# A change to a kernel

A Trainium2 kernel in Tile for eight cores. Each change is traced through the code before it is run; then its result is given, and at the end why.

## The inputs

From the reference program:

~~~python
D_MODEL = 1024
BATCH = 1
SEQ = 1024
DEPTH = 1
N_MIXERS = 2
N_HGRN_LAYERS = (DEPTH + N_MIXERS - 1) // N_MIXERS
N_ATTN_LAYERS = (DEPTH - 1 + N_MIXERS - 1) // N_MIXERS
HGRN_HEAD_DIM = 128
HGRN_HEADS = D_MODEL // HGRN_HEAD_DIM
HGRN_CHUNK = 64
ATTN_HEADS = 16
ATTN_HEAD_DIM = D_MODEL // ATTN_HEADS
DILATED_GROUPS = ((128, 1), (512, 4), (2048, 16))
N_GROUPS = len(DILATED_GROUPS)
ATTN_BLOCK = 128
MLP_HIDDEN = 4 * D_MODEL
NORM_EPS = 1e-6
kernel_name = "hybrid_hgrn2_dilated_attn_trunk"
_drawn_inputs = setup_float32
def setup_float32(seed: int = 0) -> dict:
    key = jax.random.key(0)
    ks = jax.random.split(key, 13)
    nrm = lambda k, shape: jax.random.normal(k, shape, jnp.float32)
    d = D_MODEL
    return {
        "x": nrm(ks[0], (BATCH, SEQ, d)),
        "norm_mix": 1.0 + 0.02 * nrm(ks[1], (DEPTH, d)),
        "norm_mlp": 1.0 + 0.02 * nrm(ks[2], (DEPTH, d)),
        "norm_final": 1.0 + 0.02 * nrm(ks[3], (d,)),
        "hgrn_w_in": nrm(ks[4], (N_HGRN_LAYERS, d, 4 * d)) * d ** -0.5,
        "hgrn_lower_bound": 0.5 * nrm(ks[5], (N_HGRN_LAYERS, d)),
        "hgrn_out_norm": 1.0 + 0.02 * nrm(ks[6], (N_HGRN_LAYERS, d)),
        "hgrn_w_out": nrm(ks[7], (N_HGRN_LAYERS, d, d)) * d ** -0.5,
        "attn_w_qkv": nrm(ks[8], (N_ATTN_LAYERS, d, N_GROUPS * 3 * d)) * d ** -0.5,
        "attn_w_out": nrm(ks[9], (N_ATTN_LAYERS, d, d)) * d ** -0.5,
        "mlp_w1": nrm(ks[10], (DEPTH, d, MLP_HIDDEN)) * d ** -0.5,
        "mlp_w2": nrm(ks[11], (DEPTH, MLP_HIDDEN, d)) * MLP_HIDDEN ** -0.5,
    }
def setup_float32(seed=0):
    import zlib
    import numpy as np
    out = dict(_drawn_inputs(seed))
    spreads = {}
    factors = {'norm_mix': 3.256, 'norm_mlp': 10.342, 'norm_final': 9.034, 'hgrn_out_norm': 4.951}
    for name, (base, spread) in spreads.items():
        noise = np.random.default_rng([zlib.crc32(name.encode()), seed]).standard_normal(out[name].shape)
        drawn = base * np.exp(spread * noise) if base else spread * noise
        out[name] = __import__('jax').numpy.asarray(drawn.astype(out[name].dtype))
    for name, factor in factors.items():
        out[name] = (out[name] * factor).astype(out[name].dtype)
    return out
def setup_inputs():
    return {k: jnp.asarray(v).astype(jnp.bfloat16) for k, v in setup_float32(0).items()}
~~~

## The kernel

This version passes the check below.

~~~python
import numpy as np
import ml_dtypes
import concourse.bass as bass
import concourse.tile as tile
from concourse import mybir
F32 = mybir.dt.float32
BF16 = mybir.dt.bfloat16
U8 = mybir.dt.uint8
ACT = mybir.ActivationFunctionType
ALU = mybir.AluOpType
GROUPS = [list(range(8))]
EPS = 1e-6
D = 1024
NL = 6
PE = mybir.EngineType.PE
SP = mybir.EngineType.SP
def input_shard_spec():
    return {}
def _consts():
    ident = np.eye(128, dtype=np.float32).astype(ml_dtypes.bfloat16)
    m = np.zeros((128, NL, 32), dtype=np.uint8)
    s = np.arange(32)[:, None]
    t = np.arange(32)[None, :]
    one = np.zeros((NL, 32, 32), dtype=np.uint8)
    one[0] = s == t
    for l in range(5):
        one[l + 1] = ((s >> (l + 1)) == (t >> (l + 1))) & (((t >> l) & 1) == 1) & (((s >> l) & 1) == 0)
    for j in range(4):
        m[32 * j:32 * j + 32] = one.transpose(1, 0, 2)
    return ident, m
def kernel(tc: tile.TileContext, ins: dict, outs: list) -> None:
    nc = tc.nc
    x = ins["x"]
    w_in = ins["hgrn_w_in"]
    w_out = ins["hgrn_w_out"]
    w1 = ins["mlp_w1"]
    w2 = ins["mlp_w2"]
    out = outs[0]
    SYNC = mybir.DependencyInfo(mybir.DependencyClass.Sync, mybir.DependencyReason.DATA)
    ident_np, mask_np = _consts()
    ident_d = nc.inline_tensor(ident_np, name="ident_c")
    mask_d = nc.inline_tensor(mask_np.reshape(128, NL * 32), name="mask_c")
    W2A = 12
    with tc.sbuf_pool(name="wts", bufs=1) as wts, tc.sbuf_pool(name="keep", bufs=1) as keep, \
            tc.psum_pool(name="ps", bufs=1) as ps, tc.manual_schedule():
        w1_sb = wts.tile([128, 8, 4096], BF16, name="w1_sb")
        w2_sb = wts.tile([128, W2A, 1024], BF16, name="w2_sb")
        wo_sb = wts.tile([128, 8, 1024], BF16, name="wo_sb")
        ident = keep.tile([128, 128], BF16, name="ident")
        masks = keep.tile([128, NL, 32], U8, name="masks")
        g_mix = keep.tile([128, 8], BF16, name="g_mix")
        g_mixf = keep.tile([128, 8], F32, name="g_mixf")
        g_mlp = keep.tile([128, 8], BF16, name="g_mlp")
        g_on = keep.tile([128, 8], BF16, name="g_on")
        g_fin = keep.tile([128, 1024], BF16, name="g_fin")
        nhalf = keep.tile([128, 8], F32, name="nhalf")
        rstd = keep.tile([128, 8], F32, name="rstd")
        ss = keep.tile([128, 8], F32, name="ss")
        st = keep.tile([128, 8], F32, name="st")
        og = [keep.tile([128, 4, 128], BF16, name=f"og{h}") for h in range(2)]
        ogx = [keep.tile([128, 4, 128], BF16, name=f"ogx{h}") for h in range(2)]
        xown = keep.tile([128, 1024], BF16, name="xown")
        xoT = keep.tile([128, 8, 128], BF16, name="xoT")
        x1T = keep.tile([128, 8, 128], BF16, name="x1T")
        x1g = keep.tile([128, 8, 128], BF16, name="x1g")
        a = keep.tile([128, 32, 128], BF16, name="a")
        fall = keep.tile([128, 8, 1024], BF16, name="fall")
        zeros = keep.tile([128, 512], BF16, name="zeros")
        nc.vector.memset(zeros[:], 0.0)
        nc.scalar.preload_act_table(ACT.Sigmoid)
        nc.vector.memset(nhalf[:], -0.5)
        nc.scalar.dma_start(out=ident[:], in_=ident_d[:, :])
        chain = []
        def load(eng, o, i, depth=None):
            ins_ = eng.dma_start(out=o, in_=i)
            if depth is not None and len(chain) >= depth:
                tc.add_manual_dep(ins_.ins, chain[-depth].name, SYNC)
            chain.append(ins_.ins)
        with tc.collective(replica_groups=GROUPS, shared_outs=[ogx[0][:], ogx[1][:]], sems=2) as cc:
            with tc.sbuf_pool(name="ph1", bufs=1) as ph1, tc.sbuf_pool(name="hp", bufs=2) as hp:
                win_sb = ph1.tile([128, 8, 4, 128], BF16, name="win_sb")
                xT = ph1.tile([128, 8, 1024], BF16, name="xT")
                xts = [fall[:, c, :] for c in range(8)]
                V = ph1.tile([128, 8, 128], BF16, name="V")
                gs = ph1.tile([128, 8, 128], BF16, name="gs")
                S32 = ph1.tile([128, 128], F32, name="S32")
                def load_w(j):
                    load(nc.sync, win_sb[:, :, j, :],
                         w_in[0, :, bass.ds(pid * 128 + j * 1024, 128)].rearrange("(k p) n -> p k n", p=128))
                for c in range(4):
                    load(nc.sync, xts[c], x[0, c * 128:(c + 1) * 128, :])
                pid = nc.sync.partition_id()
                load_w(1)
                with nc.allow_non_contiguous_dma(reason="small gains"):
                    load(nc.sync, g_mix[:], ins["norm_mix"][0, :].rearrange("(k p) -> p k", p=128))
                load_w(0)
                for c in range(4, 8):
                    load(nc.sync, xts[c], x[0, c * 128:(c + 1) * 128, :])
                load(nc.sync, masks[:].rearrange("p a b -> p (a b)"), mask_d[:, :])
                load_w(2)
                load_w(3)
                load(nc.sync, xown[:], x[0].rearrange("(c r p) d -> c r p d", c=8, r=8)[:, bass.ds(pid, 1), :, :])
                with nc.allow_non_contiguous_dma(reason="small gains"):
                    load(nc.sync, g_on[:], ins["hgrn_out_norm"][0, :].rearrange("(k p) -> p k", p=128))
                    load(nc.sync, g_mlp[:], ins["norm_mlp"][0, :].rearrange("(k p) -> p k", p=128))
                for i in range(4):
                    load(nc.sync, wo_sb[:, 2 * i:2 * i + 2, :],
                         w_out[0, i * 256:(i + 1) * 256, :].rearrange("(h p) n -> p h n", p=128), 3)
                for i in range(16):
                    load(nc.sync, w1_sb[:, :, i * 256:(i + 1) * 256],
                         w1[0, :, i * 256:(i + 1) * 256].rearrange("(k p) n -> p k n", p=128), 3)
                load(nc.sync, g_fin[:], ins["norm_final"][:].unsqueeze(0).to_broadcast([128, 1024]))
                for i in range(W2A // 2):
                    load(nc.sync, w2_sb[:, 2 * i:2 * i + 2, :],
                         w2[0, i * 256:(i + 1) * 256, :].rearrange("(m p) n -> p m n", p=128), 3)
                def scale_w(j, eng, k0=0, k1=8):
                    eng.tensor_tensor(out=win_sb[:, k0:k1, j, :], in0=win_sb[:, k0:k1, j, :],
                                      in1=g_mix[:, k0:k1].unsqueeze(2).to_broadcast([128, k1 - k0, 128]), op=ALU.mult)
                def warm(n):
                    wps = ps.tile([128, 512], F32, name="ig", bufs=2)
                    for _ in range(n):
                        nc.tensor.matmul(wps[:], zeros[:, 0:128], zeros[:], start=True, stop=True)
                def sq(c, eng):
                    junk = ph1.tile([128, 1024], BF16, name="junk", bufs=1)
                    if eng == "act":
                        nc.scalar.activation(out=junk[:], in_=xts[c], func=ACT.Square, accum_out=ss[:, c:c + 1])
                    else:
                        nc.vector.scalar_tensor_tensor(out=junk[:], in0=xts[c], scalar=1.0, in1=xts[c], op0=ALU.mult,
                                                       op1=ALU.mult, accum_out=ss[:, c:c + 1])
                def rs(c):
                    nc.gpsimd.tensor_scalar(out=rstd[:, c:c + 1], in0=ss[:, c:c + 1], scalar1=1.0 / D, scalar2=EPS,
                                            op0=ALU.mult, op1=ALU.add)
                    nc.gpsimd.tensor_tensor(out=rstd[:, c:c + 1], in0=rstd[:, c:c + 1], in1=nhalf[:, 0:1], op=ALU.pow)
                def sc(c):
                    nc.vector.tensor_scalar(out=xts[c], in0=xts[c], scalar1=rstd[:, c:c + 1], scalar2=None, op0=ALU.mult)
                tps = {}
                def tr(c):
                    tps[c] = ps.tile([128, 8, 128], BF16, name="tp", bufs=2)
                    for k in range(8):
                        nc.tensor.transpose(tps[c][:, k, :], fall[:, c, k * 128:(k + 1) * 128], ident[:])
                def ev(c, eng):
                    if eng == "act":
                        nc.scalar.copy(out=xT[:, :, c * 128:(c + 1) * 128], in_=tps[c][:])
                    else:
                        nc.vector.tensor_copy(out=xT[:, :, c * 128:(c + 1) * 128], in_=tps[c][:])
                class Half:
                    pass
                def start(h):
                    H = Half()
                    H.h = h
                    H.cs = slice(h * 512, (h + 1) * 512)
                    H.F = [hp.tile([128, 512 >> l], F32, name=f"F{l}") for l in range(8)]
                    H.kB = hp.tile([128, 512], BF16, name="kB")
                    H.qs = hp.tile([128, 512], BF16, name="qs")
                    H.qA = hp.tile([128, 512], BF16, name="qA")
                    H.P32 = hp.tile([128, 4, 32], BF16, name="P32")
                    H.PT = hp.tile([128, 4, 128], BF16, name="PT")
                    nc.gpsimd.memset(H.P32[:], 0.0)
                    nc.gpsimd.memset(H.PT[:], 0.0)
                    return H
                def proj_f(H, u, n=4):
                    if u == 0:
                        H.fT = ps.tile([128, 512], F32, name="qf", bufs=2)
                    for k in range(u * 8 // n, (u + 1) * 8 // n):
                        nc.tensor.matmul(H.fT[:], win_sb[:, k, 1, :], xT[:, k, H.cs], start=(k == 0), stop=(k == 7))
                    if u == n - 1:
                        nc.scalar.activation(out=H.F[0][:], in_=H.fT[:], func=ACT.Sigmoid)
                        nc.scalar.activation(out=H.kB[:], in_=H.fT[:], func=ACT.Sigmoid, scale=-1.0)
                def proj_q(H, u, n=4):
                    if u == 0:
                        H.qT = ps.tile([128, 512], F32, name="qf", bufs=2)
                    for k in range(u * 8 // n, (u + 1) * 8 // n):
                        nc.tensor.matmul(H.qT[:], win_sb[:, k, 0, :], xT[:, k, H.cs], start=(k == 0), stop=(k == 7))
                    if u == n - 1:
                        sq = ph1.tile([128, 512], F32, name="sq")
                        nc.scalar.activation(out=sq[:], in_=H.qT[:], func=ACT.Sigmoid)
                        nc.vector.scalar_tensor_tensor(out=H.qs[:], in0=H.qT[:], scalar=128.0 ** -0.5, in1=sq[:],
                                                       op0=ALU.mult, op1=ALU.mult)
                        nc.vector.tensor_tensor(out=H.qA[:], in0=H.qs[:], in1=H.F[0][:], op=ALU.mult)
                igs = {}
                def proj_ig(c, u):
                    if u == 0:
                        igs[c] = ps.tile([128, 256], F32, name="ig", bufs=2)
                    ig = igs[c]
                    for k in range(4 * u, 4 * u + 4):
                        nc.tensor.matmul(ig[:], xT[:, k, c * 128:(c + 1) * 128],
                                         win_sb[:, k, 2:4, :].rearrange("p a b -> p (a b)"),
                                         start=(k == 0), stop=(k == 7))
                    if u == 1:
                        sg = hp.tile([128, 128], F32, name="sg")
                        nc.scalar.copy(out=V[:, c, :], in_=ig[:, 0:128])
                        nc.scalar.activation(out=sg[:], in_=ig[:, 128:256], func=ACT.Sigmoid)
                        nc.vector.tensor_tensor(out=gs[:, c, :], in0=ig[:, 128:256], in1=sg[:], op=ALU.mult)
                def ftree(H, l):
                    pr = H.F[l][:].rearrange("p (n two) -> p n two", two=2)
                    nc.vector.tensor_tensor(out=H.F[l + 1][:], in0=pr[:, :, 0], in1=pr[:, :, 1], op=ALU.mult)
                def upd(H, l):
                    w = 1 << l
                    n = 512 // (2 * w)
                    qv = H.qA[:].rearrange("p (n two w) -> p n two w", two=2, w=w)
                    kv = H.kB[:].rearrange("p (n two w) -> p n two w", two=2, w=w)
                    fv = H.F[l][:].rearrange("p (n two) -> p n two", two=2)
                    f0 = fv[:, :, 0:1].to_broadcast([128, n, w])
                    f1 = fv[:, :, 1:2].to_broadcast([128, n, w])
                    nc.vector.tensor_tensor(out=qv[:, :, 1, :], in0=qv[:, :, 1, :], in1=f0, op=ALU.mult)
                    nc.gpsimd.tensor_tensor(out=kv[:, :, 0, :], in0=kv[:, :, 0, :], in1=f1, op=ALU.mult)
                def level(H, lv):
                    qA, kB, PT = H.qA, H.kB, H.PT
                    if lv <= 5:
                        qq = H.qs if lv == 0 else qA
                        S = ps.tile([128, 4, 32], F32, name="S", bufs=2)
                        for c in range(4):
                            for j in range(4):
                                o = c * 128 + 32 * j
                                nc.tensor.matmul(S[32 * j:32 * j + 32, c, :], kB[:, o:o + 32], qq[:, o:o + 32],
                                                 start=True, stop=True)
                        if lv > 0:
                            upd(H, lv - 1)
                        nc.vector.copy_predicated(H.P32[:], masks[:, lv:lv + 1, :].to_broadcast([128, 4, 32]), S[:])
                        ftree(H, lv)
                    elif lv == 6:
                        S5 = ps.tile([128, 4, 32], F32, name="S", bufs=2)
                        for c in range(4):
                            for jj in range(2):
                                o = c * 128 + 64 * jj
                                nc.tensor.matmul(S5[64 * jj:64 * jj + 32, c, :], kB[:, o:o + 32], qA[:, o + 32:o + 64],
                                                 start=True, stop=True)
                        upd(H, 5)
                        ftree(H, 6)
                        for jj in range(2):
                            nc.scalar.copy(out=PT[64 * jj:64 * jj + 32, :, 64 * jj + 32:64 * jj + 64],
                                           in_=S5[64 * jj:64 * jj + 32, :, :])
                        for j in range(4):
                            nc.vector.tensor_copy(out=PT[32 * j:32 * j + 32, :, 32 * j:32 * j + 32],
                                                  in_=H.P32[32 * j:32 * j + 32, :, :])
                    else:
                        S6 = ps.tile([128, 4, 64], F32, name="S", bufs=2)
                        for c in range(4):
                            o = c * 128
                            nc.tensor.matmul(S6[0:64, c, :], kB[:, o:o + 64], qA[:, o + 64:o + 128], start=True, stop=True)
                        upd(H, 6)
                        nc.scalar.copy(out=PT[0:64, :, 64:128], in_=S6[0:64, :, :])
                state = {"bf": None}
                def finish_a(H):
                    kt_ps = ps.tile([128, 4, 128], BF16, name="S", bufs=2)
                    for c in range(4):
                        nc.tensor.transpose(kt_ps[:, c, :], H.kB[:, c * 128:(c + 1) * 128], ident[:])
                    H.kT = hp.tile([128, 4, 128], BF16, name="kT")
                    nc.scalar.copy(out=H.kT[:], in_=kt_ps[:])
                def finish_b(H):
                    h = H.h
                    H.U = ps.tile([128, 4, 128], F32, name="S", bufs=2)
                    for c in range(4 if h == 0 else 3):
                        nc.tensor.matmul(H.U[:, c, :], H.kT[:, c, :], V[:, 4 * h + c, :], start=True, stop=True)
                    H.O = ps.tile([128, 4, 128], F32, name="S", bufs=2)
                    H.so = hp.tile([128, 4], F32, name="so")
                    H.ro = hp.tile([128, 4], F32, name="ro")
                    H.sb = [state["bf"]]
                def chain_s(H, c):
                    if H.h == 1 and c == 3:
                        return
                    if H.sb[c] is None:
                        nc.vector.tensor_copy(out=S32[:], in_=H.U[:, c, :])
                    else:
                        nc.vector.scalar_tensor_tensor(out=S32[:], in0=S32[:], scalar=H.F[7][:, c:c + 1], in1=H.U[:, c, :],
                                                       op0=ALU.mult, op1=ALU.add)
                    sbf = hp.tile([128, 128], BF16, name="sbf", bufs=4)
                    nc.vector.tensor_copy(out=sbf[:], in_=S32[:])
                    H.sb.append(sbf)
                    state["bf"] = sbf
                def out_o(H, c):
                    first = H.sb[c] is None
                    nc.tensor.matmul(H.O[:, c, :], H.PT[:, c, :], V[:, 4 * H.h + c, :], start=True, stop=first)
                    if not first:
                        nc.tensor.matmul(H.O[:, c, :], H.qA[:, c * 128:(c + 1) * 128], H.sb[c][:], start=False, stop=True)
                    junk2 = hp.tile([128, 128], BF16, name="junk2")
                    nc.scalar.activation(out=junk2[:], in_=H.O[:, c, :], func=ACT.Square, accum_out=H.so[:, c:c + 1])
                    nc.gpsimd.tensor_scalar(out=H.ro[:, c:c + 1], in0=H.so[:, c:c + 1], scalar1=1.0 / 128, scalar2=EPS,
                                            op0=ALU.mult, op1=ALU.add)
                    nc.gpsimd.tensor_tensor(out=H.ro[:, c:c + 1], in0=H.ro[:, c:c + 1], in1=nhalf[:, 0:1], op=ALU.pow)
                def out_g(H, c):
                    nc.vector.scalar_tensor_tensor(out=og[H.h][:, c, :], in0=H.O[:, c, :], scalar=H.ro[:, c:c + 1],
                                                   in1=gs[:, 4 * H.h + c, :], op0=ALU.mult, op1=ALU.mult)
                def finish_c(H):
                    out_o(H, 0)
                    chain_s(H, 0)
                    out_o(H, 1)
                    chain_s(H, 1)
                    out_g(H, 0)
                    out_o(H, 2)
                    chain_s(H, 2)
                    out_g(H, 1)
                    out_o(H, 3)
                    out_g(H, 2)
                    out_g(H, 3)
                def send(h):
                    return cc.remote_dma_broadcast_einops(
                        ogx[h][:].rearrange("p a b -> p (a b)"), og[h][:].rearrange("p a b -> p (a b)"),
                        remote_sem=cc.sems[h], rearrange="R (S p) f -> S (R p) f")
                def arrive(h, inc):
                    cc.wait_inc(cc.sems[h], inc, acquire=[ogx[h][:]])
                def own_T():
                    tpx = ps.tile([128, 8, 128], BF16, name="tp", bufs=2)
                    for k in range(8):
                        nc.tensor.transpose(tpx[:, k, :], xown[:, k * 128:(k + 1) * 128], ident[:])
                    nc.scalar.copy(out=xoT[:], in_=tpx[:])
                def mix_a(h):
                    hs = slice(64 * h, 64 * h + 64)
                    tpo = ps.tile([128, 4, 8, 16], BF16, name="tp", bufs=2)
                    for c in range(4):
                        nc.tensor.transpose(tpo[:, c, :, :].rearrange("p a b -> p (a b)"), ogx[h][:, c, :], ident[:])
                    oT = keep.tile([128, 8, 4, 16], BF16, name="oT", bufs=2)
                    nc.vector.tensor_tensor(out=oT[:], in0=tpo[:].rearrange("p c h t -> p h c t"),
                                            in1=g_on[:].unsqueeze(2).unsqueeze(3).to_broadcast([128, 8, 4, 16]), op=ALU.mult)
                    mx = ps.tile([128, 8, 64], F32, name="tp", bufs=2)
                    for d in range(8):
                        for hh in range(8):
                            nc.tensor.matmul(mx[:, d, :], wo_sb[:, hh, d * 128:(d + 1) * 128],
                                             oT[:, hh, :, :].rearrange("p a b -> p (a b)"), start=(hh == 0), stop=(hh == 7))
                        if d % 4 == 3:
                            ds = slice(d - 3, d + 1)
                            nc.vector.tensor_tensor(out=x1T[:, ds, hs], in0=mx[:, ds, :], in1=xoT[:, ds, hs], op=ALU.add)
                            nc.vector.tensor_tensor(out=x1g[:, ds, hs], in0=x1T[:, ds, hs],
                                                    in1=g_mlp[:, ds].unsqueeze(2).to_broadcast([128, 4, 64]), op=ALU.mult)
                def mlp1(h, g):
                    hs = slice(64 * h, 64 * h + 64)
                    hps = ps.tile([128, 8, 64], F32, name="qf", bufs=2)
                    for m in range(8):
                        mm = 8 * g + m
                        for k in range(8):
                            nc.tensor.matmul(hps[:, m, :], w1_sb[:, k, mm * 128:(mm + 1) * 128], x1g[:, k, hs],
                                             start=(k == 0), stop=(k == 7))
                    r = keep.tile([128, 8, 64], F32, name="r", bufs=2)
                    nc.scalar.activation(out=r[:], in_=hps[:], func=ACT.Relu)
                    nc.vector.tensor_tensor(out=a[:, 8 * g:8 * g + 8, hs], in0=r[:], in1=r[:], op=ALU.mult)
                A = start(0)
                B = start(1)
                warm(9)
                for c in range(4):
                    sq(c, "act")
                    rs(c)
                sc(0)
                tr(0)
                warm(1)
                sc(1)
                tr(1)
                warm(1)
                ev(0, "dve")
                sc(2)
                tr(2)
                warm(1)
                ev(1, "act")
                sc(3)
                tr(3)
                warm(1)
                ev(2, "dve")
                ev(3, "dve")
                scale_w(1, nc.vector)
                scale_w(0, nc.gpsimd)
                for c in (4, 5, 6):
                    sq(c, "act")
                    rs(c)
                    sc(c)
                proj_f(A, 0, 1)
                sq(7, "dve")
                rs(7)
                proj_q(A, 0, 1)
                tr(4)
                tr(5)
                ev(4, "act")
                sc(7)
                tr(6)
                ev(5, "dve")
                tr(7)
                scale_w(2, nc.gpsimd)
                level(A, 0)
                ev(6, "act")
                ev(7, "act")
                proj_f(B, 0)
                proj_f(B, 1)
                level(A, 1)
                proj_f(B, 2)
                proj_f(B, 3)
                level(A, 2)
                scale_w(3, nc.vector, 0, 4)
                proj_q(B, 0)
                proj_q(B, 1)
                level(A, 3)
                scale_w(3, nc.vector, 4, 8)
                proj_q(B, 2)
                proj_q(B, 3)
                level(A, 4)
                proj_ig(0, 0)
                proj_ig(0, 1)
                level(A, 5)
                proj_ig(1, 0)
                proj_ig(1, 1)
                level(A, 6)
                level(B, 0)
                proj_ig(2, 0)
                level(A, 7)
                proj_ig(2, 1)
                level(B, 1)
                finish_a(A)
                proj_ig(3, 0)
                proj_ig(3, 1)
                level(B, 2)
                finish_b(A)
                finish_c(A)
                chain_s(A, 3)
                inc = send(0)
                proj_ig(4, 0)
                level(B, 3)
                proj_ig(4, 1)
                level(B, 4)
                proj_ig(5, 0)
                proj_ig(5, 1)
                level(B, 5)
                proj_ig(6, 0)
                proj_ig(6, 1)
                level(B, 6)
                proj_ig(7, 0)
                proj_ig(7, 1)
                level(B, 7)
                own_T()
                finish_a(B)
                finish_b(B)
                finish_c(B)
                arrive(0, inc)
                inc = send(1)
                mix_a(0)
                for g in range(4):
                    mlp1(0, g)
                arrive(1, inc)
        with tc.sbuf_pool(name="ph2", bufs=1) as ph2:
            w2b = ph2.tile([128, 32 - W2A, 1024], BF16, name="w2b")
            for i in range((32 - W2A) // 2):
                load(nc.sync, w2b[:, 2 * i:2 * i + 2, :],
                     w2[0, (W2A + 2 * i) * 128:(W2A + 2 * i + 2) * 128, :].rearrange("(m p) n -> p m n", p=128), 3)
            mix_a(1)
            gather = tc.collective(replica_groups=GROUPS, shared_outs=[fall[:]], sems=1)
            cc = gather.__enter__()
            for g in range(4):
                mlp1(1, g)
            x1p = ps.tile([128, 1024], BF16, name="tp", bufs=2)
            for k in range(8):
                nc.tensor.transpose(x1p[:, k * 128:(k + 1) * 128], x1T[:, k, :], ident[:])
            x1 = ph2.tile([128, 1024], F32, name="x1")
            nc.scalar.copy(out=x1[:], in_=x1p[:])
            junk3 = ph2.tile([128, 1024], BF16, name="junk3")
            nc.scalar.activation(out=junk3[:], in_=x1[:], func=ACT.Square, accum_out=st[:, 0:1])
            nc.gpsimd.tensor_scalar(out=st[:, 1:2], in0=st[:, 0:1], scalar1=1.0 / D, scalar2=EPS, op0=ALU.mult, op1=ALU.add)
            nc.vector.reciprocal(out=st[:, 2:3], in_=st[:, 1:2])
            x2 = ph2.tile([128, 1024], F32, name="x2")
            fin = ph2.tile([128, 1024], BF16, name="fin")
            y = [ps.tile([128, 512], F32, name="ig", bufs=2) for n in range(2)]
            for m in range(32):
                for n in range(2):
                    sl = slice(n * 512, (n + 1) * 512)
                    nc.tensor.matmul(y[n][:], a[:, m, :], w2_sb[:, m, sl] if m < W2A else w2b[:, m - W2A, sl],
                                     start=(m == 0), stop=(m == 31))
            for n in range(2):
                sl = slice(n * 512, (n + 1) * 512)
                nc.vector.scalar_tensor_tensor(out=x2[:, sl], in0=y[n][:], scalar=st[:, 2:3], in1=x1[:, sl],
                                               op0=ALU.mult, op1=ALU.add)
                junk4 = ph2.tile([128, 512], BF16, name="junk4")
                nc.scalar.activation(out=junk4[:], in_=x2[:, sl], func=ACT.Square, accum_out=st[:, 3 + n:4 + n])
            nc.vector.tensor_tensor(out=st[:, 5:6], in0=st[:, 3:4], in1=st[:, 4:5], op=ALU.add)
            nc.gpsimd.tensor_scalar(out=st[:, 6:7], in0=st[:, 5:6], scalar1=1.0 / D, scalar2=EPS, op0=ALU.mult, op1=ALU.add)
            nc.gpsimd.tensor_tensor(out=st[:, 7:8], in0=st[:, 6:7], in1=nhalf[:, 0:1], op=ALU.pow)
            nc.vector.scalar_tensor_tensor(out=fin[:], in0=x2[:], scalar=st[:, 7:8], in1=g_fin[:], op0=ALU.mult, op1=ALU.mult)
            inc = cc.remote_dma_broadcast_einops(fall[:], fin[:], remote_sem=cc.sems[0], repeat="R p f -> S p R f")
            cc.wait_inc(cc.sems[0], inc, acquire=[fall[:]])
            gather.__exit__(None, None, None)
            ov = out[0].rearrange("(c r p) d -> r c p d", c=8, r=8)
            for r8 in range(8):
                nc.sync.dma_start(out=ov[r8], in_=fall[:, r8, :])
~~~

## The check

Each version is built for the chip and then run in the instruction-level simulator with its race detector on. The run must end, and the outputs must be finite and agree with the reference within bounds. A version can fail by a data race, a semaphore race, a deadlock, NaN or inf, wrong values, a read of memory that it has not written, or a refusal by the build. The simulator fills memory that was never written with NaN and refuses most reads of bytes that still belong to an earlier tile. Tile gives a tile its slot at its first write; tiles of one tag take their slots in the order in which the code first writes them, while other ready work may be reordered; a deadlock over slots is found when the kernel is built.

## Change 1, to the kernel above

~~~diff
--- before.py
+++ after.py
@@ -355,60 +355,70 @@
                 warm(1)
                 ev(2, "dve")
                 ev(3, "dve")
-                scale_w(1, nc.vector)
-                scale_w(0, nc.gpsimd)
+                scale_w(1, nc.gpsimd)
+                scale_w(0, nc.vector)
                 for c in (4, 5, 6):
                     sq(c, "act")
                     rs(c)
                     sc(c)
                 proj_f(A, 0, 1)
-                sq(7, "dve")
+                proj_q(A, 0, 1)
+                sq(7, "act")
                 rs(7)
-                proj_q(A, 0, 1)
                 tr(4)
                 tr(5)
+                scale_w(2, nc.gpsimd)
+                level(A, 0)
                 ev(4, "act")
                 sc(7)
+                ev(5, "dve")
                 tr(6)
-                ev(5, "dve")
+                ev(6, "act")
+                level(A, 1)
                 tr(7)
-                scale_w(2, nc.gpsimd)
-                level(A, 0)
-                ev(6, "act")
-                ev(7, "act")
+                ev(7, "dve")
+                level(A, 2)
+                scale_w(3, nc.vector, 0, 4)
                 proj_f(B, 0)
                 proj_f(B, 1)
-                level(A, 1)
+                level(A, 3)
+                scale_w(3, nc.vector, 4, 8)
                 proj_f(B, 2)
                 proj_f(B, 3)
-                level(A, 2)
-                scale_w(3, nc.vector, 0, 4)
+                level(A, 4)
+                proj_ig(0, 0)
                 proj_q(B, 0)
                 proj_q(B, 1)
-                level(A, 3)
-                scale_w(3, nc.vector, 4, 8)
+                level(A, 5)
                 proj_q(B, 2)
                 proj_q(B, 3)
-                level(A, 4)
-                proj_ig(0, 0)
                 proj_ig(0, 1)
-                level(A, 5)
+                level(A, 6)
                 proj_ig(1, 0)
                 proj_ig(1, 1)
-                level(A, 6)
-                level(B, 0)
+                level(A, 7)
                 proj_ig(2, 0)
-                level(A, 7)
                 proj_ig(2, 1)
-                level(B, 1)
                 finish_a(A)
                 proj_ig(3, 0)
                 proj_ig(3, 1)
+                level(B, 0)
+                finish_b(A)
+                out_o(A, 0)
+                chain_s(A, 0)
+                out_o(A, 1)
+                chain_s(A, 1)
+                level(B, 1)
+                out_g(A, 0)
+                out_o(A, 2)
+                chain_s(A, 2)
+                out_g(A, 1)
+                out_o(A, 3)
+                out_g(A, 2)
+                out_g(A, 3)
+                inc = send(0)
+                chain_s(A, 3)
                 level(B, 2)
-                finish_b(A)
-                finish_c(A)
-                chain_s(A, 3)
-                inc = send(0)
                 proj_ig(4, 0)
                 level(B, 3)
                 proj_ig(4, 1)
@@ -425,8 +435,8 @@
                 own_T()
                 finish_a(B)
                 finish_b(B)
+                arrive(0, inc)
                 finish_c(B)
-                arrive(0, inc)
                 inc = send(1)
                 mix_a(0)
                 for g in range(4):
~~~

### Trace

1. The diff, hunk by hunk.
   - `scale_w(1, ...)` and `scale_w(0, ...)` swap engines (win_sb slices j=1 and j=0, SBUF).
   - `proj_q(A, 0, 1)` moves above `sq(7)`, and `sq(7)` goes from "dve" to "act" (tags qf, sq, junk; ss column 7).
   - `scale_w(2)` and `level(A, 0)` move up; `ev(5)`, `tr(6)`, `ev(6)`, `level(A, 1)`, `tr(7)`, `ev(7, "dve")` are interleaved (tags tp and S, xT).
   - Levels A 2 to 7 move earlier relative to `proj_f(B)`, `proj_q(B)` and `proj_ig` (tags S, qf, ig).
   - `level(B, 0)` now follows `finish_a(A)`. `finish_c(A)` is inlined, with `level(B, 1)` placed after `chain_s(A, 1)`. `send(0)` comes before `chain_s(A, 3)`, and `level(B, 2)` after it (tag S, bufs=2; og[0]; S32).
   - `arrive(0, inc)` moves ahead of `finish_c(B)` (cc.sems[0], ogx[0]).

2. Engine swap of `scale_w`. Both calls are `tensor_tensor` on bf16 in SBUF; neither operand is in PSUM, so GpSimd is legal. `proj_f(A)` reads j=1 and `proj_q(A)` reads j=0, both later in the code, so Tile's RAW edges cover them. Closed.

3. `sq(7, "act")`. The act branch writes all of `junk` and `ss[:, 7:8]` through `accum_out`; `rs(7)` follows, then `sc(7)`, then `tr(7)`. The row x chunk 7 is read before `sc(7)` scales it. Closed.

4. Tag tp, two slots. Can `tr(6)` find a slot? Tiles 4 and 5 hold both; `ev(4)` and `ev(5)` both stand ahead of `tr(6)`. `tr(7)` takes the slot of tile 5, read by `ev(5)`. Tiles 2 and 3 were evacuated before `tr(4)`. All of xT columns 512 to 1023 are written by `ev(4)` to `ev(7)` before `proj_f(B, 0)`. Closed.

5. Tag qf, two slots; in the changed part: fT(A), qT(A), fT(B), qT(B). The readers of fT(A) are the two sigmoids in `proj_f(A, 0, 1)`, and those of qT(A) lie in `proj_q(A, 0, 1)`, all before `proj_f(B, 0)`. Is fT(B) complete before `proj_q(B, 0)`? `proj_f(B, 3)` precedes it. Closed.

6. Tag ig, two slots. `proj_ig(0, 0)` is now opened before `proj_q(B, 0)` and closed at `proj_ig(0, 1)`, with only igs[0] open. It reads win_sb slices 2 and 3 for k 0 to 3; `scale_w(2)`, `scale_w(3, ..., 0, 4)` and `scale_w(3, ..., 4, 8)` all stand before it. Accumulation of ig stays in its own bank, qT in another tile. Closed.

7. Tag S up to `finish_a(A)`. `level(A, 0)` needs kB, qs, qA and F[0] of A, written by `proj_f(A)` and `proj_q(A)` above it. Each level writes one S tile and reads it within the same call, so levels 0 to 7 are tiles 1 to 8. `finish_a(A)` writes `kt_ps`, tile 9, and copies it out at once. `level(B, 0)` writes tile 10 and reads it in `copy_predicated`. Up to there no S tile stays open.

8. Tag S from `finish_b(A)` on. `H.U` is tile 11, written by four matmuls in `finish_b(A)`. `H.O` is tile 12, first written by `out_o(A, 0)`. Both slots are now held. The remaining readers of U are `chain_s` 0, 1, 2, 3, each through `in1=H.U[:, c, :]` or `in_=H.U[:, c, :]`. O is still to be written by `out_o(A, 1)`, `out_o(A, 2)` and `out_o(A, 3)`, and read by their Square activations and by `out_g` 0 to 3.

9. Next comes `level(B, 1)` after `chain_s(A, 1)`. It runs `S = ps.tile([128, 4, 32], F32, name="S", bufs=2)`, tile 13, whose first write is a PE matmul. Which slot is free? Tile 13 needs the slot of U or O. U is last read by `chain_s(A, 3)`, now after `send(0)`; O is last read by `out_g(A, 3)`. Both stand after `level(B, 1)` in the code, so neither slot is released by then.

10. Does this only delay, or close a cycle? The block runs under `tc.manual_schedule()`, whose name indicates that the written order is kept.
    - PE: the matmuls of tile 13 stand ahead of those of `out_o(A, 2)` and wait for a slot.
    - VectorE: `nc.vector.copy_predicated(H.P32[:], ..., S[:])` of `level(B, 1)` stands ahead of `out_g(A, 0)`, `chain_s(A, 2)` and `chain_s(A, 3)`. The Trainium skill (PSUM page) gives VectorE a strict FIFO queue.
    - So copy_predicated waits for the tile 13 matmuls, those wait for the release of U or O, and both releases need VectorE instructions behind copy_predicated. For O, `out_o(A, 2)` on PE is also behind the blocked matmul. The cycle is closed.

11. Could reordering of ready work break it? If VectorE and PE work of half A were pulled ahead of `level(B, 1)`, tile 13 could get U's slot. The manual-schedule context speaks against that. The old text had no such need: `finish_c(A)` and `chain_s(A, 3)` were complete before `level(B, 3)`, and `level(B, 2)` stood before `finish_b(A)`. With bufs=2 and two long-lived tiles, any S tile between them and their last reads is a third.

12. Remaining places. `level(B, 2)` follows `chain_s(A, 3)`, so it would be served on its own. `send(0)` reads og[0] after `out_g(A, 3)`; S32 and `state["bf"]` are set by `chain_s(A, 3)` before `finish_b(B)`. For `arrive(0, inc)` ahead of `finish_c(B)`: `inc` comes from `send(0)`, reached on every core before it, and `send(1)` overwrites the name only afterwards. sbf has 4 slots: A writes four, and the first of B waits for the use of A's first, which stands earlier. No second fault.

13. Weighing. One fault stands: tile 13 of tag S is demanded while U and O hold both slots, with their last accesses later on the same in-order engines. It is a slot cycle, met when the kernel is built, before any value is computed. The remaining doubt is whether the schedule may lift half A's work over `level(B, 1)`. The forecast is a deadlock over the S slots.

Verdict before the run: it deadlocks (chance of passing: 4 in 100).

### Result

The version deadlocked.

~~~text
concourse.bass_interp.DeadlockException: Deadlock detected!
Tile S_668 (needed by I-669, InstMatmult from kernel.py::215) is waiting for a slot of tag 'S' (without tag= or offset=, a tile's tag is its name) of pool 'ps' (bufs=2); all of that tag's slots are held by S_643, S_648.
If the tiles on a line above must be live at the same time, raise bufs= for their tag or give some of them another tag.
Core 0, ins I-670, InstMatmult from kernel.py::215 deadlocked waiting for instruction I-669, InstMatmult from kernel.py::215 to start in instruction I-670
Core 0, ins I-671, InstMatmult from kernel.py::215 deadlocked waiting for instruction I-669, InstMatmult from kernel.py::215 to start in instruction I-671
Core 0, ins I-673, InstMatmult from kernel.py::215 deadlocked waiting for instruction I-670, InstMatmult from kernels/tile_own_b
~~~

## Trying a fix

Steps 8 to 10 of the trace found this fault. S_668 is their tile 13, the score tile of `level(B, 1)`, first written by matmul I-669. The holders S_643 and S_648 are `H.U` and `H.O` of half A. I-670 and I-671 only queue behind I-669. The call must leave the span between `finish_b(A)` and `chain_s(A, 3)`.

~~~diff
--- before.py
+++ after.py
@@ -409,5 +409,4 @@
                 out_o(A, 1)
                 chain_s(A, 1)
-                level(B, 1)
                 out_g(A, 0)
                 out_o(A, 2)
@@ -419,4 +418,5 @@
                 inc = send(0)
                 chain_s(A, 3)
+                level(B, 1)
                 level(B, 2)
                 proj_ig(4, 0)
~~~

With `level(B, 1)` after `chain_s(A, 3)`, no S tile is first written while U and O have accesses ahead, so two slots suffice and the early `send(0)` stays. The levels of B keep their order 0, 1, 2. No tile or byte is added. Tags tp, qf, ig and sbf release each slot by earlier lines. The small remaining risk is a fault hidden by the deadlock, such as around the moved `arrive(0, inc)`, which only declares the count. Chance of passing: 93 in 100.

The patched version passed the check.

The pass confirms that taking `level(B, 1)` out of the span of `H.U` and `H.O` cures the deadlock, and that the early `arrive(0, inc)` does no harm; the patched version was not run on a chip. "must leave the span" is too strong: `H.O` is free after `out_g(A, 3)`, and the tag of `H.U` is another place to mend. The tags `tp`, `qf`, `ig` and `S` already take two PSUM banks each, all eight, so neither the `bufs=3` that the message suggests nor a new tag would fit; an existing tag that is idle there, such as `tp`, could hold `H.U`. Given up is `level(B, 1)` amid half A's output work.

## Why change 1 failed

A tile holds its slot from its first write to its last access, so tiles of one tag that must be live together need as many slots; the deadlock message gives the second half of that rule. Before the change, `level(B, 2)` stood before `finish_b(A)` and `level(B, 3)` after `chain_s(A, 3)`, so no third `S` tile came between. The build stops while instructions are being ordered, so nothing reaches a chip.

The trace in hindsight. The forecast was right, and for the right cause; steps 8 to 10 decided it.

One detail of step 7 is false: `level(A, 0)` does not read `qA`, since `qq` is `H.qs` at `lv == 0` and `upd` runs only for `lv > 0`. Nothing rests on it.

Step 10 rested partly on a guess from the name `tc.manual_schedule()`. Step 11 left open whether half A's work could be lifted over `level(B, 1)`. The result settles that it was not. Step 12 found no second fault, and the patched version bears that out: it keeps the early `arrive(0, inc)` and passes. By default `cc.wait_inc` executes nothing and holds no engine, so `finish_c(B)` does not wait there.

To carry over. When a change interleaves one stage's calls with another's, count the tiles of each pool tag live between a tile's first write and its last access in the written order. A first write of one more tile than `bufs`, placed before the releasing reads, blocks them where, as here, they stand behind it or its readers on the in-order engines.
